# A change to a kernel

A Trainium2 kernel in Tile. Each change is traced through the code before it is run; then its result is given, and at the end why.

## The inputs

From the reference program:

~~~python
D_MODEL = 2048
BATCH = 1
SEQ = 256
DEPTH = 1
EPS = 1e-6
SSD_WIDTH = D_MODEL // 2
SSD_HEAD_DIM = 64
SSD_HEADS = SSD_WIDTH // SSD_HEAD_DIM
SSD_GROUPS = 2
SSD_STATE = 128
SSD_CONV = 4
SSD_CHUNK = 128
ATT_WIDTH = D_MODEL - SSD_WIDTH
ATT_HEAD_DIM = 128
ATT_HEADS = ATT_WIDTH // ATT_HEAD_DIM
ATT_KV_HEADS = 4
IDX_HEADS = 16
IDX_HEAD_DIM = 64
IDX_TOPK_MAX = 256
Q_BLOCK = 128
D_FF = 4 * D_MODEL
MIX_WIDTH = SSD_WIDTH + ATT_WIDTH
DT_COL_SCALE = 0.1
N_Z = SSD_WIDTH
N_BC = SSD_GROUPS * SSD_STATE
CONV_CH = SSD_WIDTH + 2 * N_BC
N_DT = SSD_HEADS
N_Q = ATT_HEADS * ATT_HEAD_DIM
N_KV = ATT_KV_HEADS * ATT_HEAD_DIM
N_QI = IDX_HEADS * IDX_HEAD_DIM
N_KI = IDX_HEAD_DIM
N_WI = IDX_HEADS
IN_SIZES = (N_Z, CONV_CH, N_DT, N_Q, N_KV, N_KV, N_QI, N_KI, N_WI)
IN_WIDTH = N_Z + CONV_CH + N_DT + N_Q + 2 * N_KV + N_QI + N_KI + N_WI
kernel_name = "hymba_ssd_dsa_hybrid"
_drawn_inputs = setup_inputs
def setup_inputs(seed: int = 0) -> dict:
    key = jax.random.key(seed)
    ks = jax.random.split(key, 20)
    f32 = jnp.float32
    nrm = lambda k, shape, s: jax.random.normal(k, shape, f32) * s
    gain = lambda k, shape: 1.0 + 0.02 * jax.random.normal(k, shape, f32)
    x = jax.random.normal(ks[0], (BATCH, SEQ, D_MODEL), f32)
    col_scale = jnp.ones((IN_WIDTH,), f32).at[N_Z + CONV_CH:N_Z + CONV_CH + N_DT].set(DT_COL_SCALE)
    w_in = nrm(ks[1], (DEPTH, D_MODEL, IN_WIDTH), D_MODEL ** -0.5) * col_scale
    conv_w = nrm(ks[2], (DEPTH, SSD_CONV, CONV_CH), SSD_CONV ** -0.5)
    conv_b = nrm(ks[3], (DEPTH, CONV_CH), 0.01)
    u = jax.random.uniform(ks[4], (DEPTH, SSD_HEADS), f32)
    dt0 = jnp.exp(u * (jnp.log(0.1) - jnp.log(0.001)) + jnp.log(0.001))
    dt_bias = dt0 + jnp.log(-jnp.expm1(-dt0))
    a_log = jnp.log(jax.random.uniform(ks[5], (DEPTH, SSD_HEADS), f32, 1.0, 16.0))
    d_skip = 1.0 + 0.1 * jax.random.normal(ks[6], (DEPTH, SSD_HEADS), f32)
    return {
        "x": x,
        "g_mix": gain(ks[7], (DEPTH, D_MODEL)),
        "w_in": w_in,
        "conv_w": conv_w,
        "conv_b": conv_b,
        "dt_bias": dt_bias,
        "a_log": a_log,
        "d_skip": d_skip,
        "g_ssd": gain(ks[8], (DEPTH, SSD_WIDTH)),
        "g_q": gain(ks[9], (DEPTH, ATT_HEAD_DIM)),
        "g_k": gain(ks[10], (DEPTH, ATT_HEAD_DIM)),
        "g_kidx": gain(ks[11], (DEPTH, IDX_HEAD_DIM)),
        "w_out": nrm(ks[12], (DEPTH, MIX_WIDTH, D_MODEL), MIX_WIDTH ** -0.5),
        "g_mlp": gain(ks[13], (DEPTH, D_MODEL)),
        "w_up": nrm(ks[14], (DEPTH, D_MODEL, D_FF), D_MODEL ** -0.5),
        "w_down": nrm(ks[15], (DEPTH, D_FF, D_MODEL), D_FF ** -0.5),
    }
def setup_inputs(seed=0):
    import zlib
    import numpy as np
    out = dict(_drawn_inputs(seed))
    spreads = {}
    factors = {'conv_b': 7.509, 'g_ssd': 4.752, 'g_q': 8.0, 'g_k': 8.0, 'g_kidx': 4.74, 'g_mlp': 3.415}
    for name, (base, spread) in spreads.items():
        noise = np.random.default_rng([zlib.crc32(name.encode()), seed]).standard_normal(out[name].shape)
        drawn = base * np.exp(spread * noise) if base else spread * noise
        out[name] = __import__('jax').numpy.asarray(drawn.astype(out[name].dtype))
    for name, factor in factors.items():
        out[name] = (out[name] * factor).astype(out[name].dtype)
    return out
~~~

## The kernel

This version passes the check below.

~~~python
from contextlib import ExitStack
import numpy as np
import concourse.bass as bass
import concourse.tile as tile
from concourse import mybir
from concourse._compat import with_exitstack
F32 = mybir.dt.float32
F32R = mybir.dt.float32r
I32 = mybir.dt.int32
AF = mybir.ActivationFunctionType
OP = mybir.AluOpType
AX = mybir.AxisListType
P = 128
D = 2048
T = 256
NB = T // P
KT = D // P
DFF = 8192
EPS = 1e-6
NEG = -3.0e38
TAKEN = -3.4e38
MASKED = -1.0e30
TOPK = 64
HP = 600
WARM = 9
WB = 5
RB = 4
SPARE = 64
SHIFT_T = 16
Z0, XBC0, DT0, Q0, K0, V0, QI0, KI0, WI0, END = (
    0, 1024, 2560, 2576, 3600, 4112, 4624, 5648, 5712, 5728)
M0W = 304
IN_BLOCKS = [
    ("k", [(K0, V0)]),
    ("m0", [(KI0, END), (DT0, Q0), (V0, V0 + 208)]),
    ("qi", [(QI0, KI0)]),
    ("xbc", [(XBC0, DT0)]),
    ("m1", [(V0 + 208, QI0)]),
    ("q0", [(Q0, Q0 + 512)]),
    ("q1", [(Q0 + 512, K0)]),
    ("z0", [(Z0, Z0 + 512)]),
    ("z1", [(Z0 + 512, XBC0)]),
]
PAIRED = ("qi", "xbc")
VC = {}
_at = 0
for _n, _w in (("g_mix", 16), ("conv_w", 48), ("conv_b", 12), ("g_ssd", 8), ("g_mlp", 16), ("g_q", 1), ("g_k", 1), ("g_ki", 1)):
    VC[_n] = _at
    _at += _w
NVC = _at
VR = {}
_at = 0
for _n, _w in (("dt_bias", 16), ("a_log", 16), ("d_skip", 16)):
    VR[_n] = _at
    _at += _w
NVR = _at
@with_exitstack
def hymba_kernel(ctx: ExitStack, tc: tile.TileContext, xn, xt, w_in, w_out, w_up, w_down, vcol, vrow, out):
    nc = tc.nc
    ctx.enter_context(tc.manual_schedule(engines={nc.tensor.engine}))
    keep = ctx.enter_context(tc.tile_pool(name="keep", bufs=1))
    wts = ctx.enter_context(tc.tile_pool(name="wts", bufs=1))
    small = ctx.enter_context(tc.tile_pool(name="small", bufs=2))
    ps = ctx.enter_context(tc.tile_pool(name="ps", bufs=4, space=bass.MemoryType.PSUM))
    mid_stack = ExitStack()
    mid = mid_stack.enter_context(tc.tile_pool(name="mid", bufs=1))
    u4 = dict(tag="u4", bufs=6)
    u2 = dict(tag="u2", bufs=6)
    Y = dict(k=20, q=8, cb=11, pv=3, gate0=10, gate1=7, res=3, rr=16, conv=9, sc=2, dec=3, y=3)
    tasks = []
    done = set()
    def advance(t):
        try:
            t[1] = next(t[0])
        except StopIteration:
            tasks.remove(t)
            done.add(t[2])
    def spawn(task, name):
        tasks.append([task, 0, name])
        advance(tasks[-1])
    def step():
        for t in list(tasks):
            if isinstance(t[1], int) and t[1] > 0:
                t[1] -= 1
            elif not isinstance(t[1], str) or t[1] in done:
                advance(t)
    def need(name):
        while name not in done:
            step()
    def vcp(name, i=0):
        return vc[:, VC[name] + i:VC[name] + i + 1]
    def operands(src, n, load=None, shift=0):
        with tc.high_priority(offset=HP):
            raw = wts.tile([P, n], F32, name="raw", tag="raw", bufs=RB)
            both = wts.tile([P, 2 * n + SPARE], F32R, name="w2", tag="w2", bufs=WB)
            hi, lo = both[:, shift:shift + n], both[:, shift + n:shift + 2 * n]
            step = n if load is None else n // 2
            for i in range(0, n, step):
                s = slice(i, i + step)
                nc.sync.dma_start(raw[:, s], src[:, s])
                if load is not None:
                    load()
                nc.scalar.copy(hi[:, s], raw[:, s])
                nc.vector.tensor_tensor(lo[:, s], raw[:, s], hi[:, s].bitcast(F32), op=OP.subtract)
        return hi, lo
    other = []
    def mp(name):
        other.append(name)
        return ps.tile([P, 512], F32, name=name, tag="mid")
    def accumulator():
        return ps.tile([P, 512], F32, name="acc", tag="acc")
    def product(src, n, left, load=None, tail=None):
        acc = [accumulator(), accumulator()]
        last = KT if tail is None else KT - 4
        def part(kt, out, b, wh, wl):
            s = slice(b * P, (b + 1) * P)
            ah, al = left(kt)
            free = tail is not None
            nc.tensor.matmul(out, ah[:, s], wh, start=(kt == 0), stop=False, skip_group_check=free)
            nc.tensor.matmul(out, al[:, s], wh, start=False, stop=False, skip_group_check=free)
            nc.tensor.matmul(out, ah[:, s], wl, start=False, stop=(kt == KT - 1), skip_group_check=free)
        kept = []
        halves = [slice(0, n // 2), slice(n // 2, n)]
        if tail is not None:
            acc.append(mp("acc_t"))
        for kt in range(KT):
            if kt % 2 == 0:
                hi, lo = operands(src[kt // 2], 2 * n, load, 0 if tail is None else SPARE - SHIFT_T)
            w = slice(kt % 2 * n, kt % 2 * n + n)
            wh, wl = hi[:, w], lo[:, w]
            if tail is None:
                for b in range(NB):
                    part(kt, acc[b][:, :n], b, wh, wl)
            elif kt < last:
                for c in halves if kt else [slice(0, n)]:
                    part(kt, acc[0][:, c], 0, wh[:, c], wl[:, c])
                for i, c in enumerate(halves):
                    part(kt, acc[1 + i][:, c], 1, wh[:, c], wl[:, c])
            else:
                kept.append((kt, wh, wl))
            step()
        if tail is not None:
            for kt, wh, wl in kept:
                for c in halves:
                    part(kt, acc[0][:, c], 0, wh[:, c], wl[:, c])
            tail(0, slice(0, n), acc[0])
            for i, c in enumerate(halves):
                for kt, wh, wl in kept:
                    part(kt, acc[1 + i][:, c], 1, wh[:, c], wl[:, c])
                tail(1, c, acc[1 + i][:, c])
        other.append("product")
        return acc
    def product_t(src, right):
        acc = accumulator().rearrange("p (c t) -> p c t", c=2)
        for i in range(4):
            hi, lo = operands(src[i], 1024, shift=SHIFT_T)
            c = i % 2
            for k in range(8):
                kt = 8 * (i // 2) + k
                x = right(kt)
                s = slice(k * P, (k + 1) * P)
                todo = [(hi, 0, 0, T), (lo, 0, 0, T), (hi, 0, T, T)]
                if other:
                    other.clear()
                    todo[:1] = [(hi, 0, 0, P), (hi, P, P, T - P)]
                for j, (w, at, fr, n) in enumerate(todo):
                    nc.tensor.matmul(acc[:, c, at:at + n], w[:, s], x[:, fr:fr + n], start=(i + k + j == 0),
                                     stop=(i >= 2 and k == 7 and j == len(todo) - 1), skip_group_check=True)
                if k % 4 == 3:
                    step()
        return acc
    ones = keep.tile([P, P], F32, name="ones")
    nc.gpsimd.memset(ones, 1.0)
    warm = small.tile([P, 1], F32, name="warm")
    nc.scalar.activation(warm, ones[:, :1], AF.Exp)
    pt = ps.tile([P, 512], F32, name="ps_w", tag="mid")
    for i in range(WARM):
        nc.tensor.matmul(pt[:, :P], ones, ones, start=True, stop=True)
    vc = keep.tile([P, NVC], F32, name="vc")
    keep.tile([P, 48], F32, name="gap0")
    hx = keep.tile([P, KT, 2 * T], F32R, name="hx")
    keep.tile([P, 16], F32, name="gap1")
    room = keep.tile([P, 4096], F32, name="room", tag="xr")
    x_done = []
    n_done = []
    ss1 = keep.tile([P, NB, 4], F32, name="ss1")
    def load_x():
        kt = len(x_done)
        xT = mid.tile([P, T], F32, name="xT", **u4)
        x_done.append(xT)
        nc.sync.dma_start(xT, xt[:, kt, :])
        if kt == 0:
            nc.scalar.dma_start(vc, vcol)
        nc.scalar.activation(hx[:, kt, :T], xT, AF.Copy, scale=vcp("g_mix", kt))
        nc.vector.scalar_tensor_tensor(hx[:, kt, T:], xT, vcp("g_mix", kt), hx[:, kt, :T].bitcast(F32),
                                       op0=OP.mult, op1=OP.subtract)
    def load_n():
        n_done.append(None)
        if len(n_done) % 2 == 0 and len(n_done) <= 8:
            j = len(n_done) // 2 - 1
            t = mid.tile([P, NB, 512], F32, name="xrow", **u4)
            nc.sync.dma_start(t, xn[:, :, 512 * j:512 * j + 512])
            for b in range(NB):
                nc.scalar.activation(t[:, b, :], t[:, b, :], AF.Square, accum_out=ss1[:, b, j:j + 1])
    def h_left(kt):
        return hx[:, kt, :T], hx[:, kt, T:]
    in_off = {}
    off = 0
    for name, cols in IN_BLOCKS:
        n = sum(b - a for a, b in cols)
        in_off[name] = (off, n)
        off += n * D
    def in_block(name, load=None):
        o, n = in_off[name]
        src = w_in[o:o + n * D].rearrange("(g p c) -> g p c", g=8, p=P)
        return product(src, n, h_left, load)
    def in_pair(name, i):
        o = in_off[name][0] + i * 256 * D
        return product_t(w_in[o:o + 256 * D].rearrange("(h p c) -> h p c", h=4, p=P), lambda kt: hx[:, kt, :])
    first_of_all = tc.high_priority()
    first_of_all.__enter__()
    jp = keep.tile([P, P], I32, name="jp")
    nc.gpsimd.iota(jp, pattern=[[1, P]], base=0, channel_multiplier=-1)
    ident = keep.tile([P, P], F32, name="ident")
    nc.vector.tensor_scalar(ident, jp, 0.0, None, op0=OP.is_equal)
    le = keep.tile([P, P], F32, name="le")
    nc.vector.tensor_scalar(le, jp, 0.0, None, op0=OP.is_ge)
    gt = keep.tile([P, P], F32, name="gt")
    nc.vector.tensor_scalar(gt, jp, 0.0, None, op0=OP.is_lt)
    gtr = keep.tile([P, P], F32R, name="gtr")
    nc.vector.tensor_copy(gtr, gt)
    neg = keep.tile([P, T], F32, name="neg")
    nc.vector.memset(neg[:, :P], 0.0)
    nc.vector.tensor_scalar(neg[:, P:], jp, 0.0, NEG, op0=OP.is_gt, op1=OP.mult)
    first_of_all.__exit__(None, None, None)
    def rsqrt(dst, src, scale, name, v=nc.vector):
        shape = list(src.shape)
        h = small.tile(shape, F32, name=f"rx_{name}", tag="rx")
        v.tensor_scalar(h, src, 0.5 * scale, 0.5 * EPS, op0=OP.mult, op1=OP.add)
        y = small.tile(shape, I32, name=f"ry_{name}", tag="ry")
        v.tensor_scalar(y, h.bitcast(I32), -0.5, float(0x5F3759DF - (1 << 22) - (1 << 31)), op0=OP.mult, op1=OP.add)
        yf = y.bitcast(F32)
        t = small.tile(shape, F32, name=f"rt_{name}", tag="rt")
        for it in range(3):
            v.tensor_tensor(t, yf, yf, op=OP.mult)
            v.tensor_tensor(t, t, h, op=OP.mult)
            v.tensor_scalar(t, t, 1.5, None, op0=OP.subtract)
            v.tensor_tensor(dst if it == 2 else yf, t, yf, op=OP.mult)
    rstd = keep.tile([P, NB], F32, name="rstd")
    rrow = mid.tile([P, T], F32, name="rrow")
    vr = keep.tile([P, 48], F32, name="vr")
    def stats():
        nc.sync.dma_start(vr, vrow)
        sst1 = small.tile([P, NB], F32, name="sst1", tag="sst1")
        nc.vector.tensor_reduce(out=sst1, in_=ss1, axis=AX.X, op=OP.add)
        rsqrt(rstd, sst1, 1.0 / D, "x", nc.vector)
        done.add("rstd")
        dg = mid.tile([P, NB, P], F32, name="dg", **u2)
        for b in range(NB):
            nc.vector.tensor_scalar(dg[:, b, :], ident, rstd[:, b:b + 1], None, op0=OP.mult)
        yield Y["rr"]
        pt = mp("ps_r")
        for b in range(NB):
            nc.tensor.matmul(pt[:, b * P:(b + 1) * P], ones, dg[:, b, :], start=True, stop=True)
        nc.scalar.copy(rrow, pt[:, :T])
    def evac(dst, src, b):
        nc.scalar.activation(dst, src, AF.Copy, scale=rstd[:, b:b + 1])
    xdt = room[:, :2048].rearrange("p (c x) -> p c x", c=NB)
    v = room[:, 2048:3072].rearrange("p (c x) -> p c x", c=NB)
    kT = room[:, 3072:].rearrange("p (h k) -> p h k", h=4)
    def transposes(src, n, name):
        pt = mp(f"pt_{name}")
        for i in range(n):
            nc.tensor.transpose(pt[:, i * P:(i + 1) * P], src[:, i * P:(i + 1) * P], ident)
        return pt
    def head_norm(acc, dst, gain, name):
        if name[0] != "k":
            yield "rstd"
        s4 = small.tile([P, NB, 4], F32, name="s4", tag="s4")
        r4 = small.tile([P, NB, 4], F32, name="r4", tag="r4")
        src = []
        for b in range(NB):
            t = mid.tile([P, 512], F32, name="qn", **u2)
            src.append(t)
            if name[0] == "k":
                nc.scalar.copy(t, acc[b])
            else:
                evac(t, acc[b], b)
            sq = mid.tile([P, 512], F32, name="sq", **u2)
            nc.scalar.activation(sq, t, AF.Square)
            nc.vector.tensor_reduce(out=s4[:, b, :], in_=sq.rearrange("p (h d) -> p h d", h=4), axis=AX.X, op=OP.add)
        if name[0] == "k":
            yield "rstd"
            for _ in range(2):
                nc.vector.tensor_tensor(s4, s4, rstd[:, :, None].to_broadcast([P, NB, 4]), op=OP.mult)
        rsqrt(r4, s4, 1.0 / P, name)
        if name[0] == "k":
            nc.vector.tensor_tensor(r4, r4, rstd[:, :, None].to_broadcast([P, NB, 4]), op=OP.mult)
        for b in range(NB):
            s3 = src[b].rearrange("p (h d) -> p h d", h=4)
            nc.vector.tensor_tensor(s3, s3, r4[:, b, :, None].to_broadcast([P, 4, P]), op=OP.mult)
        yield Y[name[0]]
        for b in range(NB):
            p = transposes(src[b], 4, name)
            nc.scalar.activation(dst[b], p.rearrange("p (h t) -> p h t", h=4), AF.Copy, scale=gain)
            yield 0
    sm = [mid.tile([P, 96], F32, name=f"sm{b}") for b in range(NB)]
    kss = keep.tile([P, NB], F32, name="kss")
    krs = keep.tile([P, NB], F32, name="krs")
    kih = mid.tile([P, T], F32R, name="kih")
    kil = mid.tile([P, 2, T], F32R, name="kil")
    qis = []
    wis = mid.tile([P, NB, 16], F32, name="wis")
    def index_keys():
        for b in range(NB):
            j = small.tile([P, 64], F32, name="kj", tag="kj")
            nc.scalar.activation(j, sm[b][:, :64], AF.Square, accum_out=kss[:, b:b + 1])
        rsqrt(krs, kss, 1.0 / 64, "ki")
        kd = []
        for b in range(NB):
            kd.append(mid.tile([P, 2, 64], F32, name=f"kd{b}", **u2))
            for r in range(2):
                nc.vector.tensor_scalar(kd[b][:, r, :], sm[b][:, :64], krs[:, b:b + 1], None, op0=OP.mult)
            nc.vector.tensor_scalar(wis[:, b, :], sm[b][:, 64:80], rstd[:, b:b + 1], 0.25, op0=OP.mult, op1=OP.mult)
        yield 7
        pt = mp("ps_ki")
        for b in range(NB):
            nc.tensor.transpose(pt[:, b * P:(b + 1) * P], kd[b].rearrange("p r d -> p (r d)"), ident)
        nc.vector.tensor_scalar(kih, pt[:, :T], vcp("g_ki"), None, op0=OP.mult)
        for i in range(2):
            s, o = slice(64 * i, 64 * i + 64), slice(64 - 64 * i, 128 - 64 * i)
            nc.vector.scalar_tensor_tensor(kil[s, i, :], pt[s, :T], vcp("g_ki")[s], kih[s].bitcast(F32),
                                           op0=OP.mult, op1=OP.subtract)
            nc.gpsimd.memset(kil[o, i, :].bitcast(F32), 0.0)
    def index_queries(acc):
        st = mid.tile([P, 4, T], F32R, name="qis", **u4)
        qis.append(st)
        s4 = st.rearrange("p (c r) t -> p c r t", r=2)
        for i in range(2):
            s, o = slice(64 * i, 64 * i + 64), slice(64 - 64 * i, 128 - 64 * i)
            nc.scalar.copy(s4[s, :, i, :], acc[s])
            nc.vector.tensor_tensor(s4[o, :, i, :], acc[s], s4[s, :, i, :].bitcast(F32), op=OP.subtract)
    def row(n, w=16):
        return vr[:, VR[n]:VR[n] + w]
    dt = mid.tile([P, NB, 16], F32, name="dt")
    adt = mid.tile([P, NB, 16], F32, name="adt")
    adh = mid.tile([P, NB, 16], F32R, name="adh")
    adl = mid.tile([P, NB, 16], F32R, name="adl")
    dst_ = mid.tile([P, 16], F32, name="dstate")
    eac = mid.tile([P, 16], F32, name="eac")
    def rates():
        ea = mid.tile([P, 16], F32, name="ea")
        nc.scalar.activation(ea, row("a_log"), AF.Exp)
        e = mid.tile([P, NB, 16], F32, name="sp_e")
        for b in range(NB):
            nc.vector.tensor_tensor(dt[:, b, :], sm[b][:, 80:96], row("dt_bias"), op=OP.add)
        na = mid.tile([P, NB, 16], F32, name="sp_a")
        nc.vector.scalar_tensor_tensor(na, dt, -1.0, dt, op0=OP.mult, op1=OP.max)
        nc.scalar.activation(e, na, AF.Exp, scale=-1.0)
        s = mid.tile([P, NB, 16], F32, name="sp_s")
        nc.vector.tensor_scalar(s, e, 2.0, None, op0=OP.add)
        nc.vector.reciprocal(s, s)
        nc.vector.tensor_tensor(s, s, e, op=OP.mult)
        u = mid.tile([P, NB, 16], F32, name="sp_u")
        nc.vector.tensor_tensor(u, s, s, op=OP.mult)
        pl = mid.tile([P, NB, 16], F32, name="sp_p")
        nc.vector.tensor_scalar(pl, u, 1.0 / 17, None, op0=OP.mult)
        for k in (15, 13, 11, 9, 7, 5, 3):
            nc.vector.scalar_tensor_tensor(pl, pl, 1.0 / k, u, op0=OP.add, op1=OP.mult)
        nc.vector.scalar_tensor_tensor(pl, pl, 1.0, s, op0=OP.add, op1=OP.mult)
        nc.vector.tensor_scalar(dt, dt, 0.0, None, op0=OP.max)
        nc.vector.scalar_tensor_tensor(dt, pl, 2.0, dt, op0=OP.mult, op1=OP.add)
        for b in range(NB):
            nc.vector.scalar_tensor_tensor(adt[:, b, :], dt[:, b, :], -1.0, ea, op0=OP.mult, op1=OP.mult)
        nc.vector.tensor_copy(adh, adt)
        nc.vector.tensor_tensor(adl, adt, adh.bitcast(F32), op=OP.subtract)
        yield 12
        pt = mp("ps_cs")
        nc.tensor.matmul(pt[:, :16], gt, adt[:, 0, :], start=True, stop=True)
        nc.tensor.matmul(pt[:, 16:32], le, adt[:, 1, :], start=True, stop=True)
        nc.scalar.activation(dst_, pt[:, :16], AF.Exp)
        nc.scalar.activation(eac, pt[:, 16:32], AF.Exp)
    amask = mid.tile([P, NB, T], F32, name="amask")
    def choose(b):
        nk = (b + 1) * P
        sc = mid.tile([P, T], F32, name=f"sc{b}", tag="sc", bufs=2)
        first = True
        for g in range(4):
            pts = [mp(f"ps_s{b}").rearrange("p (r k) -> p r k", r=2) for _ in range(2)]
            for i in range(4):
                q = qis[g][:, i, b * P:(b + 1) * P]
                nc.tensor.matmul(pts[i // 2][:, i % 2, :], q, kih, start=True, stop=False)
                nc.tensor.matmul(pts[i // 2][:, i % 2, :], q, kil[:, i % 2, :], start=False, stop=True)
            for r in range(2):
                rl = mid.tile([P, 2, T], F32, name="rl", **u2)
                nc.scalar.activation(rl[:, :, :nk], pts[r][:, :, :nk], AF.Relu, scale=0.125)
                for i in range(2):
                    h = 4 * g + 2 * r + i
                    nc.vector.scalar_tensor_tensor(sc[:, :nk], rl[:, i, :nk], wis[:, b, h:h + 1],
                                                   neg[:, T - nk:] if first else sc[:, :nk],
                                                   op0=OP.mult, op1=OP.add)
                    first = False
            yield Y["sc"]
        done.add(f"scores{b}")
        for it in range(TOPK // 8):
            m8 = small.tile([P, 8], F32, name="m8", tag="m8")
            nc.vector.max(m8, sc[:, :nk])
            nc.vector.match_replace(out=sc[:, :nk], in_to_replace=m8, in_values=sc[:, :nk], imm_value=TAKEN)
            yield 1
        nc.vector.tensor_scalar(sc[:, :nk], sc[:, :nk], TAKEN, MASKED, op0=OP.is_gt, op1=OP.mult)
        nc.vector.tensor_tensor(amask[:, b, :nk], sc[:, :nk], neg[:, T - nk:], op=OP.add)
    def index():
        yield "index_keys"
        yield 5
        yield from choose(0)
        yield from choose(1)
    xs = mid.tile([P, NB, 1024], F32, name="xs")
    bc = mid.tile([P, 4, T], F32, name="bc")
    hd = lambda t: t.rearrange("p (h d) -> p h d", d=64)
    def conv(acc, i):
        pad = mid.tile([P, 2, T + 3], F32, name="pad", tag="pad", bufs=2)
        nc.gpsimd.memset(pad[:, :, :3], 0.0)
        nc.vector.tensor_tensor(pad[:, :, 3:], acc, rrow[:, None, :].to_broadcast([P, 2, T]), op=OP.mult)
        o = mid.tile([P, 2, T], F32, name="xc", **u2) if i < 4 else bc[:, 2 * (i - 4):2 * (i - 4) + 2, :]
        for j in range(2):
            ct = 2 * i + j
            nc.scalar.activation(o[:, j, :], pad[:, j, 0:T], AF.Copy, scale=vcp("conv_w", ct))
            for k in range(1, 4):
                nc.vector.scalar_tensor_tensor(o[:, j, :], pad[:, j, k:k + T], vcp("conv_w", 12 * k + ct), o[:, j, :],
                                               op0=OP.mult, op1=OP.add)
            nc.scalar.activation(o[:, j, :], o[:, j, :], AF.Silu, bias=vcp("conv_b", ct))
        if i < 4:
            yield Y["conv"]
            pt = mp("ps_xs")
            for c in range(NB):
                for j in range(2):
                    nc.tensor.transpose(pt[:, (2 * c + j) * P:(2 * c + j + 1) * P], o[:, j, c * P:(c + 1) * P], ident)
            x4 = pt.rearrange("p (c h d) -> p c h d", c=NB, d=64)
            for dst, f in ((xs, row("d_skip")[:, None, 4 * i:4 * i + 4, None]), (xdt, dt[:, :, 4 * i:4 * i + 4, None])):
                nc.vector.tensor_tensor(dst[:, :, 256 * i:256 * i + 256].rearrange("p c (h d) -> p c h d", d=64), x4,
                                        f.to_broadcast([P, NB, 4, 64]), op=OP.mult)
    xdd = [None]
    bn = mid.tile([P, T], F32, name="bn")
    cbm = mid.tile([P, NB, 2, P], F32, name="cbm")
    def inputs():
        yield "conv3"
        xdd[0] = mid.tile([P, 1024], F32, name="xdd", **u4)
        nc.vector.tensor_tensor(hd(xdd[0]), hd(xdt[:, 0, :]), dst_[:, :, None].to_broadcast([P, 16, 64]), op=OP.mult)
    def states():
        yield "conv5"
        yield "inputs"
        yield Y["cb"]
        for c in range(NB):
            pt = mp("ps_cb")
            for g in range(2):
                s_ = slice(c * P, (c + 1) * P)
                nc.tensor.matmul(pt[:, g * P:(g + 1) * P], bc[:, g, s_], bc[:, 2 + g, s_], start=True, stop=True)
            nc.vector.tensor_tensor(cbm[:, c], pt[:, :T].rearrange("p (g l) -> p g l", g=2),
                                    le[:, None, :].to_broadcast([P, 2, P]), op=OP.mult)
        pt = mp("ps_bn")
        for g in range(2):
            nc.tensor.transpose(pt[:, g * P:(g + 1) * P], bc[:, g, :P], ident)
        nc.scalar.copy(bn, pt[:, :T])
        yield 6
        state = mid.tile([P, 1024], F32, name="state", **u4)
        xdd.append(state)
        for g in range(2):
            pt = mp("ps_st")
            nc.tensor.matmul(pt, bn[:, g * P:(g + 1) * P], xdd[0][:, 512 * g:512 * g + 512], start=True, stop=True)
            nc.scalar.copy(state[:, 512 * g:512 * g + 512], pt)
            yield 0
    def ssd(c, g):
        m = []
        for q in range(2):
            h0 = 8 * g + 4 * q
            vvs = []
            for a in (adh, adl):
                vvs.append(mid.tile([P, 4, P], F32R, name="vv", tag="vv", bufs=4))
                nc.gpsimd.tensor_tensor(vvs[-1], le[:, None, :].to_broadcast([P, 4, P]),
                                        a[:, c, h0:h0 + 4].bitcast(F32)[:, :, None].to_broadcast([P, 4, P]), op=OP.mult)
            yield Y["dec"]
            pt = mp("ps_dec")
            for i in range(2):
                nc.tensor.matmul(pt, gtr, vvs[i], start=(i == 0), stop=(i == 1))
            mt = mid.tile([P, 4, P], F32, name="mt", **u2)
            nc.scalar.activation(mt, pt.rearrange("p (h l) -> p h l", h=4), AF.Exp)
            nc.vector.tensor_tensor(mt, mt, cbm[:, c, g, None, :].to_broadcast([P, 4, P]), op=OP.mult)
            m.append(mt)
        yield Y["y"]
        pt = mp("ps_y")
        for i in range(8):
            h = 8 * g + i
            nc.tensor.matmul(pt[:, 64 * i:64 * i + 64], m[i // 4][:, i % 4, :], xdt[:, c, 64 * h:64 * h + 64],
                             start=True, stop=True)
        half = xs[:, c, 512 * g:512 * g + 512]
        nc.vector.tensor_tensor(half, half, pt, op=OP.add)
        if c == 1:
            pt = mp("ps_yo")
            nc.tensor.matmul(pt, bc[:, 2 + g, P:], xdd[1][:, 512 * g:512 * g + 512], start=True, stop=True)
            t = mid.tile([P, 512], F32, name="yo", **u2)
            nc.vector.tensor_tensor(hd(t), hd(pt), eac[:, 8 * g:8 * g + 8, None].to_broadcast([P, 8, 64]), op=OP.mult)
            nc.vector.tensor_tensor(half, half, t, op=OP.add)
        yield 0
    def ssd_all():
        yield "states"
        yield 2
        for g in range(2):
            for c in range(NB):
                yield from ssd(c, g)
            done.add(f"ssd{g}")
    yah = mid.tile([P, 8, T], F32R, name="yah")
    yal = mid.tile([P, 8, T], F32R, name="yal")
    def split(hi, lo, k0, b, pt):
        p3 = pt.rearrange("p (k t) -> p k t", k=4)
        s = slice(b * P, (b + 1) * P)
        nc.scalar.copy(hi[:, k0:k0 + 4, s], p3)
        nc.vector.tensor_tensor(lo[:, k0:k0 + 4, s], p3, hi[:, k0:k0 + 4, s].bitcast(F32), op=OP.subtract)
    def attend(hp, b, qT):
        nk = (b + 1) * P
        L = mid.tile([P, 4, T], F32, name=f"L{b}", **u4)
        mx = small.tile([P, 4], F32, name="mx", tag="mx")
        sm4 = small.tile([P, 4], F32, name="sm4", tag="sm4")
        for r in range(2):
            pt = mp(f"ps_l{b}").rearrange("p (r k) -> p r k", r=2)
            for i in range(2):
                nc.tensor.matmul(pt[:, i, :nk], qT[:, 2 * r + i, :], kT[:, 2 * hp + r, :nk], start=True, stop=True)
            nc.vector.scalar_tensor_tensor(L[:, 2 * r:2 * r + 2, :nk], pt[:, :, :nk], float(P) ** -0.5,
                                           amask[:, b, None, :nk].to_broadcast([P, 2, nk]),
                                           op0=OP.mult, op1=OP.add)
        nc.vector.tensor_reduce(out=mx, in_=L[:, :, :nk], axis=AX.X, op=OP.max)
        nc.vector.tensor_scalar(mx, mx, -1.0, None, op0=OP.mult)
        for h in range(4):
            nc.scalar.activation(L[:, h, :nk], L[:, h, :nk], AF.Exp, bias=mx[:, h:h + 1],
                                 accum_out=sm4[:, h:h + 1])
        nc.vector.reciprocal(sm4, sm4)
        nc.vector.tensor_tensor(L[:, :, :nk], L[:, :, :nk], sm4[:, :, None].to_broadcast([P, 4, nk]), op=OP.mult)
        yield 7
        pT = []
        for kb in range(b + 1):
            t = mid.tile([P, 512], F32, name=f"pT{b}{kb}", **u2)
            pt = mp(f"ps_pt{b}")
            for i in range(4):
                nc.tensor.transpose(pt[:, i * P:(i + 1) * P], L[:, i, kb * P:(kb + 1) * P], ident)
            nc.scalar.copy(t, pt)
            pT.append(t)
        yield Y["pv"]
        pt = mp(f"ps_o{b}")
        for r in range(2):
            hk = 2 * hp + r
            for kb in range(b + 1):
                nc.tensor.matmul(pt[:, r * T:(r + 1) * T], v[:, kb, hk * P:(hk + 1) * P],
                                 pT[kb][:, r * T:(r + 1) * T], start=(kb == 0), stop=(kb == b))
        split(yah, yal, 4 * hp, b, pt)
    def attention(hp, acc):
        q = [mid.tile([P, 4, P], F32, name=f"qT{hp}{b}", tag="qT", bufs=3) for b in range(NB)]
        yield from head_norm(acc, q, vcp("g_q"), f"q{hp}")
        yield "k"
        yield "index"
        yield 2
        for b in (1, 0):
            spawn(attend(hp, b, q[b]), f"att{hp}{b}")
            yield 3
    def split_rows(rows, hi, lo, k0, gain):
        for k in range(0, 4, 2):
            pt = mp("ps_sr").rearrange("p (k t) -> p k t", k=2)
            for i in range(2):
                for b in range(NB):
                    nc.tensor.transpose(pt[:, i, b * P:(b + 1) * P], rows[b][:, (k + i) * P:(k + i + 1) * P], ident)
            for i in range(2):
                kt = k0 + k + i
                nc.scalar.activation(hi[:, kt, :], pt[:, i, :], AF.Copy, scale=gain(kt))
                nc.vector.scalar_tensor_tensor(lo[:, kt, :], pt[:, i, :], gain(kt), hi[:, kt, :].bitcast(F32),
                                               op0=OP.mult, op1=OP.subtract)
            yield 0
    ys = {}
    def gate(g, acc):
        s2 = small.tile([P, NB], F32, name="s2", tag="s2")
        r2 = small.tile([P, NB], F32, name="r2", tag="r2")
        zs = []
        for b in range(NB):
            zs.append(mid.tile([P, 512], F32, name="zs", **u2))
            nc.scalar.activation(zs[b], acc[b], AF.Silu, scale=rstd[:, b:b + 1])
        yield f"ssd{g}"
        rows = [xs[:, b, 512 * g:512 * g + 512] for b in range(NB)]
        for b in range(NB):
            nc.vector.tensor_tensor(rows[b], rows[b], zs[b], op=OP.mult)
            j = mid.tile([P, 512], F32, name="zj", **u2)
            nc.scalar.activation(j, rows[b], AF.Square, accum_out=s2[:, b:b + 1])
        rsqrt(r2, s2, 1.0 / 512, f"z{g}", nc.vector)
        hi = mid.tile([P, 4, T], F32R, name="ysh", **u4)
        lo = mid.tile([P, 4, T], F32R, name="ysl", **u4)
        ys[g] = hi, lo
        for b in range(NB):
            nc.scalar.activation(rows[b], rows[b], AF.Copy, scale=r2[:, b:b + 1])
        yield Y[f"gate{g}"]
        yield from split_rows(rows, hi, lo, 0, lambda kt: vcp("g_ssd", 4 * g + kt))
    xr = []
    x2x = []
    def run():
        acc = in_block("k", load_x)
        spawn(head_norm(acc, [kT[:, :, b * P:(b + 1) * P] for b in range(NB)], vcp("g_k"), "k"), "k")
        acc = in_block("m0", load_n)
        spawn(stats(), "stats")
        for b in range(NB):
            evac(sm[b], acc[b][:, :96], b)
            evac(v[:, b, :208], acc[b][:, 96:M0W], b)
        spawn(index_keys(), "index_keys")
        spawn(rates(), "rates")
        for i in range(4):
            index_queries(in_pair("qi", i))
        spawn(index(), "index")
        need("stats")
        for i in range(6):
            spawn(conv(in_pair("xbc", i), i), f"conv{i}")
            if i == 3:
                spawn(inputs(), "inputs")
        spawn(states(), "states")
        acc = in_block("m1")
        for b in range(NB):
            evac(v[:, b, 208:], acc[b][:, :M0W], b)
        spawn(ssd_all(), "ssd")
        spawn(attention(0, in_block("q0")), "att0")
        spawn(attention(1, in_block("q1")), "att1")
        spawn(gate(0, in_block("z0")), "gate0")
        spawn(gate(1, in_block("z1")), "gate1")
        for hp in range(2):
            for b in range(NB):
                need(f"att{hp}")
                need(f"att{hp}{b}")
        xr = keep.tile([P, NB, D], F32, name="xr", tag="xr")
        for j in range(4):
            nc.sync.dma_start(xr[:, :, 512 * j:512 * j + 512], xn[:, :, 512 * j:512 * j + 512])
        def y_left(kt):
            if kt < 8:
                return yah[:, kt, :], yal[:, kt, :]
            need(f"gate{kt // 4 - 2}")
            hi, lo = ys[kt // 4 - 2]
            return hi[:, kt % 4, :], lo[:, kt % 4, :]
        ss2 = keep.tile([P, NB, 4], F32, name="ss2")
        box = []
        def residual(j, acc):
            rows = [xr[:, b, 512 * j:512 * j + 512] for b in range(NB)]
            for b in range(NB):
                nc.vector.tensor_tensor(rows[b], rows[b], acc[b], op=OP.add)
            yield Y["res"] if j < 3 else 1
            if not box:
                box.append(keep.tile([P, KT, 2 * T], F32R, name="x2x", tag="hx"))
            yield from split_rows(rows, box[0][:, :, :T], box[0][:, :, T:], 4 * j, lambda kt: vcp("g_mlp", kt))
            for b in range(NB):
                junk = mid.tile([P, 512], F32, name="junk2", **u2)
                nc.scalar.activation(junk, rows[b], AF.Square, accum_out=ss2[:, b, j:j + 1])
        for j in range(4):
            spawn(residual(j, product(w_out[j], 512, y_left)), f"res{j}")
        return xr, box, ss2
    xr, box, ss2 = run()
    def x2(kt):
        if kt >= KT - 4:
            need("res3")
        return box[0][:, kt, :]
    first = product_t(w_up[0], x2)
    while tasks:
        step()
    sst = keep.tile([P, NB], F32, name="sst")
    rs2 = keep.tile([P, NB], F32, name="rs2")
    rs4 = keep.tile([P, NB], F32, name="rs4")
    nc.vector.tensor_reduce(out=sst, in_=ss2, axis=AX.X, op=OP.add)
    rsqrt(rs2, sst, 1.0 / D, "x2")
    nc.vector.tensor_tensor(rs4, rs2, rs2, op=OP.mult)
    mid_stack.close()
    mlp = ctx.enter_context(tc.tile_pool(name="mlp", bufs=2))
    def up(q):
        uh = mlp.tile([P, KT, T], F32R, name="uh")
        ul = mlp.tile([P, KT, T], F32R, name="ul")
        for j in range(8):
            r = mlp.tile([P, 2, T], F32, name="r")
            acc = first if q + j == 0 else product_t(w_up[8 * q + j], x2)
            nc.scalar.activation(r, acc, AF.Relu)
            nc.vector.tensor_tensor(r, r, acc, op=OP.mult)
            s = slice(2 * j, 2 * j + 2)
            nc.scalar.copy(uh[:, s, :], r)
            nc.vector.tensor_tensor(ul[:, s, :], r, uh[:, s, :].bitcast(F32), op=OP.subtract)
        return uh, ul
    def down(q, u):
        for j in range(4):
            def add(b, c, acc):
                c = slice(512 * j + c.start, 512 * j + c.stop)
                nc.vector.scalar_tensor_tensor(xr[:, b, c], acc, rs4[:, b:b + 1], xr[:, b, c], op0=OP.mult, op1=OP.add)
                if q == 3:
                    nc.sync.dma_start(out[b * P:(b + 1) * P, c], xr[:, b, c])
            end = q == 3 and j == 3
            acc = product(w_down[4 * q + j], 512, lambda kt: (u[0][:, kt, :], u[1][:, kt, :]), tail=add if end else None)
            for b in range(0 if end else NB):
                add(b, slice(0, 512), acc[b])
    u = [up(0)]
    for q in range(1, 4):
        u.append(up(q))
        down(q - 1, u[q - 1])
    down(3, u[3])
def _tiles(w, n):
    m = w.shape[1] // n
    return np.ascontiguousarray(w.reshape(8, 2, P, m, n).transpose(3, 0, 2, 1, 4)).reshape(m, 8, P, 2 * n)
def _pairs(w):
    m = w.shape[1] // 256
    return np.ascontiguousarray(w.reshape(2, 8, P, m, 2, P).transpose(3, 0, 4, 2, 1, 5)).reshape(m, 4, P, 1024)
def kernel(x, g_mix, w_in, conv_w, conv_b, dt_bias, a_log, d_skip, g_ssd, g_q, g_k, g_kidx, w_out, g_mlp,
           w_up, w_down):
    import concourse.bacc as bacc
    from concourse.bass_utils import run_bass_kernel_spmd as run
    a = {k: np.asarray(v) for k, v in locals().items() if k in _NAMES}
    x2 = a["x"].reshape(T, D)
    wi = a["w_in"][0]
    wo = a["w_out"][0]
    order = np.r_[1024:2048, 0:1024]
    wd = a["w_down"][0]
    arrays = {
        "xn": np.ascontiguousarray(x2.reshape(NB, P, D).transpose(1, 0, 2)),
        "xt": np.ascontiguousarray(x2.T.reshape(KT, P, T).transpose(1, 0, 2)),
        "w_in": np.concatenate([
            (_pairs(wi[:, cols[0][0]:cols[0][1]]) if name in PAIRED else
             _tiles(np.concatenate([wi[:, s:e] for s, e in cols], axis=1), sum(e - s for s, e in cols))).ravel()
            for name, cols in IN_BLOCKS]),
        "w_out": _tiles(wo[order], 512),
        "w_up": _pairs(a["w_up"][0]),
        "w_down": np.concatenate([_tiles(wd[q * D:(q + 1) * D], 512) for q in range(4)]),
        "vcol": np.ascontiguousarray(np.concatenate([
            a["g_mix"][0].reshape(16, P), a["conv_w"][0].reshape(48, P), a["conv_b"][0].reshape(12, P),
            a["g_ssd"][0].reshape(8, P), a["g_mlp"][0].reshape(16, P), a["g_q"], a["g_k"], np.concatenate([a["g_kidx"], a["g_kidx"]], axis=1)]).T),
        "vrow": np.ascontiguousarray(np.broadcast_to(np.concatenate([
            a["dt_bias"][0], a["a_log"][0], a["d_skip"][0]]), (P, NVR))),
    }
    nc = bacc.Bacc("TRN2", target_bir_lowering=False, num_devices=1)
    args = {k: nc.dram_tensor(f"in_{k}", v.shape, F32, kind="ExternalInput").ap() for k, v in arrays.items()}
    out = nc.dram_tensor("out_y", (T, D), F32, kind="ExternalOutput").ap()
    with tile.TileContext(nc) as tc:
        hymba_kernel(tc, out=out, **args)
    r = run(nc, [{f"in_{k}": v for k, v in arrays.items()}], core_ids=[0])
    return r.results[0]["out_y"].reshape(1, T, D)
_NAMES = ("x", "g_mix", "w_in", "conv_w", "conv_b", "dt_bias", "a_log", "d_skip", "g_ssd", "g_q", "g_k", "g_kidx",
          "w_out", "g_mlp", "w_up", "w_down")
~~~

## The check

Each version is built for the chip and then run in the instruction-level simulator with its race detector on. The run must end, and the outputs must be finite and agree with the reference within bounds. A version can fail by a data race, a semaphore race, a deadlock, NaN or inf, wrong values, a read of memory that it has not written, or a refusal by the build. The simulator fills memory that was never written with NaN and refuses most reads of bytes that still belong to an earlier tile. Tile gives a tile its slot at its first write; tiles of one tag take their slots in the order in which the code first writes them, while other ready work may be reordered; a deadlock over slots is found when the kernel is built. The race detector takes semaphore waits and drains, with what follows from them, as order. Queue order serves between TensorE's matmuls and transposes, except in the row-tile case below; on another engine it does not order a compute instruction's write after an earlier compute instruction's read, whatever the distance. It also counts as data races, when nothing orders them, two engines on one PSUM bank and 32-partition quadrant, reads included; two matmuls from different row tiles of one tiling mode into one bank and quadrant; and two Pool instructions in which different Q7 cores both read or both write the same 16 partitions, the cores being counted from each operand's start partition. A wait on an engine's compute instruction covers its earlier compute instructions. Most reads of SBUF or PSUM bytes last written under another tensor's name are refused, padding included.

## Change 1, to the kernel above

~~~diff
--- before.py
+++ after.py
@@ -27,6 +27,10 @@
 RB = 4
 SPARE = 64
 SHIFT_T = 16
+WEAVES = [None, ("m", 2, 2), ("o", 2, 2), ("om", 2, 2),
+          None, ("m", 32, 2), ("o", 32, 2), ("om", 32, 2),
+          None, ("m", 2, 16), ("o", 2, 16), ("om", 2, 16),
+          ("m", 128, 2), ("om", 128, 2), ("m", 8, 8), None]
 Z0, XBC0, DT0, Q0, K0, V0, QI0, KI0, WI0, END = (
     0, 1024, 2560, 2576, 3600, 4112, 4624, 5648, 5712, 5728)
 M0W = 304
@@ -109,13 +113,23 @@
         return ps.tile([P, 512], F32, name=name, tag="mid")
     def accumulator():
         return ps.tile([P, 512], F32, name="acc", tag="acc")
-    def product(src, n, left, load=None, tail=None):
+    def woven(a, k, i):
+        return a.rearrange("p (k c i) -> p c k i", k=k, i=i)
+    def straight(a, k, i):
+        return a.rearrange("p (c k i) -> p c k i", k=k, i=i)
+    def product(src, n, left, load=None, tail=None, weave=None):
         acc = [accumulator(), accumulator()]
         last = KT if tail is None else KT - 4
         def part(kt, out, b, wh, wl):
             s = slice(b * P, (b + 1) * P)
             ah, al = left(kt)
             free = tail is not None
+            if weave is not None:
+                where, k, i = weave
+                if "o" in where:
+                    out = woven(out, k, i)
+                if "m" in where:
+                    wh, wl = woven(wh, k, i), woven(wl, k, i)
             nc.tensor.matmul(out, ah[:, s], wh, start=(kt == 0), stop=False, skip_group_check=free)
             nc.tensor.matmul(out, al[:, s], wh, start=False, stop=False, skip_group_check=free)
             nc.tensor.matmul(out, ah[:, s], wl, start=False, stop=(kt == KT - 1), skip_group_check=free)
@@ -682,13 +696,19 @@
         return uh, ul
     def down(q, u):
         for j in range(4):
+            weave = WEAVES[4 * q + j]
             def add(b, c, acc):
                 c = slice(512 * j + c.start, 512 * j + c.stop)
-                nc.vector.scalar_tensor_tensor(xr[:, b, c], acc, rs4[:, b:b + 1], xr[:, b, c], op0=OP.mult, op1=OP.add)
+                to = xr[:, b, c]
+                if weave is not None and weave[0] != "om":
+                    acc = (woven if weave[0] == "o" else straight)(acc, *weave[1:])
+                    to = (woven if weave[0] == "m" else straight)(to, *weave[1:])
+                nc.vector.scalar_tensor_tensor(to, acc, rs4[:, b:b + 1], to, op0=OP.mult, op1=OP.add)
                 if q == 3:
                     nc.sync.dma_start(out[b * P:(b + 1) * P, c], xr[:, b, c])
             end = q == 3 and j == 3
-            acc = product(w_down[4 * q + j], 512, lambda kt: (u[0][:, kt, :], u[1][:, kt, :]), tail=add if end else None)
+            acc = product(w_down[4 * q + j], 512, lambda kt: (u[0][:, kt, :], u[1][:, kt, :]), tail=add if end else None,
+                          weave=weave)
             for b in range(0 if end else NB):
                 add(b, slice(0, 512), acc[b])
     u = [up(0)]
~~~

### Trace

1. The diff, hunk by hunk.
- `WEAVES`: a table of 16 entries, `None` or `(where, k, i)`. No memory is touched.
- `woven` and `straight`: two views of a `[P, n]` operand, both of shape `[P, c, k, i]`. No new tile, tag or pool.
- `product(..., weave=None)`: inside `part`, `out` (a PSUM bank of tag `acc`) and/or `wh`, `wl` (slices of a `w2` slot) are viewed through `woven`.
- `down`: picks `weave` per `(q, j)`, passes it on, and in `add` reshapes `acc` and `to = xr[:, b, c]` before the one `scalar_tensor_tensor`.

2. Is the table long enough, and where does it act? The rows hold 4 + 4 + 4 + 4 = 16 entries, and `4 * q + j` runs from 0 to 15. Entry 15 is `None`, so the last product, the only one with `tail=add`, keeps its half-bank slices unchanged. Entries 0, 4 and 8 are `None` too. The calls from `in_block` and `w_out` leave `weave` at its default. `add` closes over `weave`, but it is called within the same trip of `j`, so it sees the right entry. This closes.

3. Do the factors divide? `n` is 512, and `c = 512 / (k*i)`. For (2,2) c is 128; for (32,2) c is 8; for (2,16) c is 16; for (128,2) c is 2; for (8,8) c is 8. All are whole. In `woven` element (c, k, i) sits at column `k*(C*i) + c*i + i'`, where C is the size of c. As [step, count] pairs:
- (2,2): [2,128], [256,2], [1,2].
- (32,2): [2,8], [16,32], [1,2].
- (2,16): [16,16], [256,2], [1,16].
- (128,2): [2,2], [4,128], [1,2].
- (8,8): [8,8], [64,8], [1,8].

Every pattern is a permutation of 0..511, so none leaves the bank or the slot.

4. Do the values come out in the right columns?
- "m" with (2,2): the moving stream reads columns 0, 1, 256, 257, 2, 3, ... and the output is linear, so bank position 2 holds column 256. `add` takes `straight(acc)`, whose (c=0, k=1, i=0) is position 2, and `woven(to)`, whose (0,1,0) is column 256. They agree.
- "o": linear column 2 is written to position 256. `woven(acc)` at (0,1,0) is position 256 and `straight(to)` at (0,1,0) is column 2. They agree.
- "om": column 256 goes to position 256, and `add` uses the plain views. It agrees.

The arithmetic is sound. `rs4[:, b:b + 1]` is per partition, so column order does not matter to it.

5. Does accumulation hold with a strided output? The first matmul, with `start=(kt == 0)`, writes all 512 columns of its bank in one instruction, since the pattern is a permutation. The three matmuls of each `kt` use the same `out` view, so every later write lands on columns whose bits are set. The two `acc` tiles occupy different banks. No partial clear arises, and this closes.

6. Are the matmul operands legal? The weights `ah[:, s]` are untouched. Moving and output patterns now have three free dims. A matmul carries one moving and one output pattern. The SBUF page of the Trainium skill describes an operand as a start address and step/count pairs in a 4-D tensor layout, with partitions from dim 0 alone; the partition dim stays first here. The moving and output shapes differ under "m" and "o", but `nc.tensor.matmul(pt, gtr, vvs[i])` already pairs a `[P, 512]` output with a `[P, 4, P]` moving operand of the same count. The runs have even length and unit step. Whether float32r adds a rule on innermost runs the Trainium skill does not say. Non-contiguous PSUM steps are slow, not illegal. This stays open, but with nothing against it.

7. Is `scalar_tensor_tensor` legal with the new views? It reads `acc` from PSUM, `to` from SBUF and the pointer `rs4`, and writes `to`. One tensor input is in PSUM, which is allowed, and all start at partition 0. The dtypes are 4-byte. Output and second input are the same pattern element for element, so in place is safe in value.

The dimension count remains. At `4*0 + 1`, ("m", 2, 2), `to` is [2,128], [256,2], [1,2]. Can it fold? 128 trips of 2 reach 256, but the next inner dim has step 256 and count 2, so c (step 2) over k (step 256) is not a contiguous nest, and k (step 256) over i (extent 2) is not either. It needs three free dims. Under "o" the `acc` operand needs the same.

8. Does this instruction have room for them? Instructions are 64 bytes by the Trainium skill's page on the architecture. Its page on DVE scalar operands says that the `s3s3d3_tt` layout, three 3-D patterns, has no immediates. A 3-D pattern, as a 4-byte start address plus three 16-bit steps and three counts, takes 16 bytes (the 16-bit count is taken to match the 16-bit step). Three take 48, leaving 16 for opcode, semaphore fields, dtypes, channel count and ALU op. `scalar_tensor_tensor` also needs a scalar field of 4 bytes and a second ALU op. Since the plain two-input form already has no place for an immediate, three tensors at 3-D plus a scalar do not appear to fit. Two free dims each, 12 bytes, would fit.

9. Does the printed code show this instruction with three free dims? In `attend` the operands are `[P, 2, nk]`, two free dims. In `rates` the `[P, NB, 16]` tiles are contiguous. In `conv`, `choose`, `split_rows` and `load_x` they are one run. The three-dim broadcast `dt[:, :, 4 * i:4 * i + 4, None]` is used with `tensor_tensor`, the layout that has three. So nothing printed closes the suspicion. The exact layout of `scalar_tensor_tensor` is inferred from bytes, not stated.

10. Ordering. The `xr` bytes touched by each `add` are the same columns per `b` as before, and the `out` store at `q == 3` reads `xr[:, b, c]` after it. Tile derives the waits from the accesses. Slots of `acc` are allocated as before. No race or deadlock is added.

11. Weighing. Column mapping, accumulation, bounds and order all close. The one suspicion left is the three-free-dim `scalar_tensor_tensor`, met first at weave entry 1 and repeated for every "m" and "o" entry. It would be certain on every schedule and met when the kernel is built. The remaining doubt is that the layout is deduced; if the operand is accepted, the version should pass. The forecast is a refusal by the build.

Verdict before the run: the build refuses it (chance of passing: 33 in 100).

### Result

The version was refused by the build.

~~~text
AssertionError: scalar_tensor_tensor: in1 lowers to [[4096, 128], [2, 128], [256, 2], [1, 2]], which has 3 free dimensions of more than one element; the compiler back end takes at most two besides the partition dimension (contiguous dimensions merge: slice or rearrange the operand so that they do, or issue one scalar_tensor_tensor per outer index) (the compiler back end: "ScalarTensorTensor instruction requires 2D or 3D inputs")
  line 755, in kernel: hymba_kernel(tc, out=out, **args)
  line 717, in hymba_kernel: down(q - 1, u[q - 1])
  line 713, in down: add(b, slice(0, 512), acc[b])
  line 706, in add: nc.vector.scalar_tensor_tensor(to, acc, rs4[:, b:b + 1], to, op0=OP.mult, op1=OP.add)
~~~

## Trying a fix

Step 7 found this fault. The message's in1 is `to` at weave entry 1, ("m", 2, 2): [4096, 128] is the partition dimension, and [2, 128], [256, 2], [1, 2] are the three free dimensions, against the permitted two.

~~~diff
--- before.py
+++ after.py
@@ -701,8 +701,14 @@
                 c = slice(512 * j + c.start, 512 * j + c.stop)
                 to = xr[:, b, c]
+                parts = [(to, acc)]
                 if weave is not None and weave[0] != "om":
                     acc = (woven if weave[0] == "o" else straight)(acc, *weave[1:])
                     to = (woven if weave[0] == "m" else straight)(to, *weave[1:])
-                nc.vector.scalar_tensor_tensor(to, acc, rs4[:, b:b + 1], to, op0=OP.mult, op1=OP.add)
+                    if to.shape[1] < to.shape[2]:
+                        parts = [(to[:, s, :, :], acc[:, s, :, :]) for s in range(to.shape[1])]
+                    else:
+                        parts = [(to[:, :, s, :], acc[:, :, s, :]) for s in range(to.shape[2])]
+                for dst, src in parts:
+                    nc.vector.scalar_tensor_tensor(dst, src, rs4[:, b:b + 1], dst, op0=OP.mult, op1=OP.add)
                 if q == 3:
                     nc.sync.dma_start(out[b * P:(b + 1) * P, c], xr[:, b, c])
~~~

Each instruction now fixes one index of c or k, whichever is shorter, so at most two free dimensions remain, under "m" and "o" alike. Two to eight instructions cover all 512 columns once, and the store follows them. No slot is added. The chief risk is a second refusal hidden so far: the "o" and "om" matmul outputs with three free dimensions were not reached, while the first "m" product was traced before the message. Chance of passing: 77 in 100.

The patched version passed the check.

The pass confirms that one index per instruction cures the fault for the check, and that the "o" and "om" products, which no earlier run had reached, are accepted there too; the patched version was not run on a chip. The whole weave stays, and no order beyond need is added. What is given up is the single instruction: a row block woven under "m" or "o" now takes two to eight, while one under "om" still takes one. No other printed call needs the same mending.

## Why change 1 failed

`scalar_tensor_tensor` takes at most two free dimensions of more than one element per tensor input, counted after contiguous neighbours have merged. That rule comes from the message, which names in1 and speaks of inputs; the output has in1's pattern here, so the run does not show whether the rule binds it too. Neighbours merge only where the outer step equals the inner step times the inner count. Before the change the call took a plain slice of `xr` and a plain slice of the accumulator, each one contiguous run, so the limit was never near.

On a chip. The build refuses this version, so no program exists and nothing reaches a chip.

The trace in hindsight. The forecast was right. Step 7 decided it: it found that the woven `to` at entry 1 cannot fold to fewer than three free dimensions. Step 8 reached the limit by a guess from instruction bytes; the message states the limit outright but confirms nothing about that byte layout. Step 6 left the woven matmul operands open; the patched version keeps them and passes, which settles them for this check. The mapping of step 4 and the accumulation of step 5 are borne out by the values as well. No second fault showed.

To carry over. When a change gives an operand of `scalar_tensor_tensor` a new view, write its [step, count] pairs, merge the contiguous neighbours, and see that no more than two free dimensions of more than one element remain on either tensor input.
